# A change to a kernel

A Trainium2 kernel in Tile. Each change is traced through the code before it is run; then its result is given, and at the end why.

## The inputs

From the reference program:

~~~python
D_MODEL = 2048
BATCH = 1
SEQ = 256
DEPTH = 1
PLE_DIM = 256
MIX_WIDTH = D_MODEL
HG_KEY = 128
HG_VAL = 128
HG_WIDTH = MIX_WIDTH // 2
HG_HEADS = HG_WIDTH // HG_KEY
ATT_HEAD_DIM = 128
ATT_WIDTH = MIX_WIDTH - HG_WIDTH
ATT_HEADS = ATT_WIDTH // ATT_HEAD_DIM
DILATED_BRANCHES = ((128, 1), (512, 4), (2048, 16))
ATT_BLOCK = 128
CHUNK = 64
D_FF = 5632
CONV_WIDTH = 3
EPS = 1e-6
IN_SIZES = (HG_WIDTH, HG_WIDTH, HG_WIDTH, HG_WIDTH, ATT_WIDTH, ATT_WIDTH, ATT_WIDTH)
IN_COLS = sum(IN_SIZES)
MEM_LEN = 256
HEAD_DIM = 128
N_CONV_GROUPS = 4
CONV_W = N_CONV_GROUPS * HEAD_DIM
CONV_K = 31
N_FOX_HEADS = 8
FOX_W = N_FOX_HEADS * HEAD_DIM
N_MEM_HEADS = 4
MEM_W = N_MEM_HEADS * HEAD_DIM
MIX_W = CONV_W + FOX_W + MEM_W
Q_BLOCK = 128
FORGET_BIAS_INIT = 2.0
D_IN = 3 * CONV_W + 4 * FOX_W + N_FOX_HEADS + 2 * MEM_W
_drawn_inputs = setup_inputs
def setup_inputs(seed=0):
    out = dict(first_inputs(seed))
    for name, value in second_inputs(seed + 1).items():
        if name != "x":
            out[name + "_2"] = value
    return out
def setup_inputs(seed=0):
    import zlib
    import numpy as np
    out = dict(_drawn_inputs(seed))
    spreads = {}
    factors = {'conv_b': 3.489,
     'mem_2': 3.391,
     'norm_g_2': 4.972,
     'mem_norm_g_2': 8.0,
     'b_f_2': 64.0,
     'conv_b_2': 39.043,
     'conv_ln_g_2': 42.152,
     'conv_ln_b_2': 171.871,
     'w_mem_kv_2': 3.228}
    for name, (base, spread) in spreads.items():
        noise = np.random.default_rng([zlib.crc32(name.encode()), seed]).standard_normal(out[name].shape)
        drawn = base * np.exp(spread * noise) if base else spread * noise
        out[name] = __import__('jax').numpy.asarray(drawn.astype(out[name].dtype))
    for name, factor in factors.items():
        out[name] = (out[name] * factor).astype(out[name].dtype)
    return out
~~~

## The kernel

This version passes the check below. Parts that the changes do not touch are left out, as marked.

~~~python
from collections import deque
from contextlib import ExitStack
import numpy as np
import concourse.bass as bass
import concourse.tile as tile
from concourse import mybir
from concourse._compat import with_exitstack
F32 = mybir.dt.float32
F32R = mybir.dt.float32r
U32 = mybir.dt.uint32
AF = mybir.ActivationFunctionType
ALU = mybir.AluOpType
AX = mybir.AxisListType
T = 256
D = 2048
DFF = 5632
KT = 16
EPS = 1e-6
SCALE = 128.0 ** -0.5
NEG = -1.0e30
LEVELS = (1, 2, 4, 8, 16, 32, 64)
VECS = [
# ... lines 23 to 26 left out
VOFF = {}
# ... lines 28 to 31 left out
NVEC = _o
C_TRI, C_CAUS, C_LNC, C_LV = 0, 128, 256, 640
NCONST = 640 + 64 * len(LEVELS)
def constants():
    c = np.zeros((128, NCONST), np.float32)
    i = np.arange(128)
    c[:, C_TRI:C_TRI + 128] = i[:, None] <= i[None, :]
    c[:, C_CAUS:C_CAUS + 128] = np.where(i[None, :] <= i[:, None], 0.0, NEG)
    t = np.arange(256)
    d = t[:, None] - t[None, :]
    n = (d >= 0) * ((d <= 128) * 1.0 + ((d <= 512) & (d % 4 == 0)) + ((d <= 2048) & (d % 16 == 0)))
    lnc = np.where(n > 0, np.log(np.maximum(n, 1.0)), NEG).astype(np.float32)
    c[:, C_LNC:C_LNC + 128] = lnc[:128, :128]
    c[:, C_LNC + 128:C_LNC + 384] = lnc[128:]
    for n, L in enumerate(LEVELS):
        t = i[i // L % 2 == 1]
        c[:, C_LV + 64 * n:C_LV + 64 * (n + 1)] = (i[:, None] // (2 * L) == t // (2 * L)) & (i[:, None] // L % 2 == 0)
    return c
def selectors():
    c = np.zeros((8, 1024), np.float32)
    for h in range(8):
        c[h, 128 * h:128 * (h + 1)] = 1.0
    return c
@with_exitstack
def body(ctx: ExitStack, tc: tile.TileContext, A: dict, out: bass.AP):
    nc = tc.nc
    pe, dve, act, pool, sp = nc.tensor, nc.vector, nc.scalar, nc.gpsimd, nc.sync
    cp = ctx.enter_context(tc.tile_pool(name="cp", bufs=1))
    rp = ctx.enter_context(tc.tile_pool(name="rp", bufs=3))
    wp = ctx.enter_context(tc.tile_pool(name="wp", bufs=4))
    gp = ctx.enter_context(tc.tile_pool(name="gp", bufs=32))
    qp = ctx.enter_context(tc.tile_pool(name="qp", bufs=6))
    st = ctx.enter_context(tc.tile_pool(name="st", bufs=20))
    pm = ctx.enter_context(tc.tile_pool(name="pm", bufs=2, space=bass.MemoryType.PSUM))
    pb = ctx.enter_context(tc.tile_pool(name="pb", bufs=4, space=bass.MemoryType.PSUM))
    cst = cp.tile([128, NCONST], F32, name="cst")
    vec = cp.tile([128, NVEC], F32, name="vec")
    ones = cp.tile([128, 128], F32, name="ones")
    epst = cp.tile([128, 1], F32, name="epst")
    bft = cp.tile([8, 1], F32, name="bft")
    mkT = cp.tile([128, 4, T], F32, name="mkT")
    mv = cp.tile([128, 2, 512], F32, name="mv")
    ident = cp.tile([128, 128], F32, name="ident")
    wfl = cp.tile([128, KT, 8], F32, name="wfl")
    def V(name, i, n=1):
        return vec[:, VOFF[name] + i:VOFF[name] + i + n]
    def G(name, shape=(128, 4, T), dt=F32):
        return gp.tile(list(shape), dt, tag="s", name=name)
    def Q1(name, n=T):
        return qp.tile([128, n], F32, tag="q", name=name)
    def small(n, name="sm"):
        return st.tile([128, 16], F32, tag="sm", name=name)[:, 0:n]
    def PM(name, shape=(128, 4, T)):
        return pm.tile(list(shape), F32, tag="m", name=name)
    def PB(name, shape):
        return pb.tile(list(shape), F32, tag="b", name=name)
    def bc(ap, n, axis=1):
        return ap.unsqueeze(axis).to_broadcast([ap.shape[0], n, ap.shape[1]] if axis == 1 else [ap.shape[0], ap.shape[1], n])
    def f32(ap):
        return ap.bitcast(F32)
    class Pair:
        def __init__(self, name, shape=(128, 4, T)):
            self.hi, self.lo = G(name + "h", shape, F32R), G(name + "l", shape, F32R)
        def put(self, ix, src):
            act.copy(out=self.hi[ix], in_=src)
            dve.tensor_tensor(out=self.lo[ix], in0=src, in1=f32(self.hi[ix]), op=ALU.subtract)
        def put_scaled(self, ix, src, col):
            act.activation(out=self.hi[ix], in_=src, func=AF.Copy, scale=col)
            dve.scalar_tensor_tensor(out=self.lo[ix], in0=src, scalar=col, in1=f32(self.hi[ix]), op0=ALU.mult, op1=ALU.subtract)
    ALL = slice(None)
    chunks = deque()
    raws = deque()
    pieces = deque()
    def queue_cols(w, k_tiles, c0, order=None, n=512, per=4):
        starts = order if order is not None else range(0, k_tiles, per)
        for k0 in starts:
            nk = min(per, k_tiles - k0)
            chunks.append((w[k0 * 128:(k0 + nk) * 128, c0:c0 + n].rearrange("(k p) f -> p k f", p=128), nk, k0))
    def load():
        while chunks and len(raws) < 3:
            c = chunks.popleft()
            if callable(c):
                c()
                continue
            src, nk, k0 = c
            t = rp.tile([128, nk, 512], F32, tag="raw", name="raw")
            sp.dma_start(out=t, in_=src)
            raws.append([t, nk, k0, 0])
    def pump(ahead=3):
        while len(pieces) < ahead:
            load()
            if not raws:
                return
            t, nk, k0, at = raws[0]
            if len(chunks) + len(raws) <= KT // 4:
                hi, lo = G("lwh", (128, 2, 512), F32R), G("lwl", (128, 2, 512), F32R)
            else:
                hi = wp.tile([128, 2, 512], F32R, tag="hi", name="hi")
                lo = wp.tile([128, 2, 512], F32R, tag="lo", name="lo")
            n = min(2, nk - at)
            src = t[:, at:at + n, :]
            act.copy(out=hi[:, 0:n, :], in_=src)
            dve.tensor_tensor(out=lo[:, 0:n, :], in0=src, in1=f32(hi[:, 0:n, :]), op=ALU.subtract)
            pieces.append((hi, lo, k0 + at, n))
            raws[0][3] += n
            if raws[0][3] == nk:
                raws.popleft()
                load()
    def next_piece():
        pump(1)
        p = pieces.popleft()
        return p
    w_in, w_out, w_up, w_down = (A[n][0] for n in ("w_in", "w_out", "w_up", "w_down"))
    w_pe, w_pg, w_in2, w_pw = (A[n][0] for n in ("w_pe", "w_pg", "w_in_2", "w_conv_pw_2"))
    w_kv, w_out2 = A["w_mem_kv_2"][0], A["w_out_2"][0]
    HF, HQ, HI, HG, AQ, AK, AV = 1024, 0, 2048, 3072, 4096, 5120, 6144
    hT = [G(f"hT{j}") for j in range(4)]
    def load_x(a, b):
        chunks.append(lambda: sp.dma_start(out=hT[a // 4][:, a % 4:a % 4 + b - a, :], in_=A["xT"][:, a:b, :]))
    def load_const(t, name):
        chunks.append(lambda: sp.dma_start(out=t, in_=A[name]))
    for a, b in ((0, 1), (1, 2), (2, 4), (4, 8), (8, 12), (12, 16)):
        if a < 4:
            queue_cols(w_in, b, HF, (a,))
            load_x(a, b)
        else:
            load_x(a, b)
            queue_cols(w_in, b, HF, (a,))
    load_const(ident, "ident")
    chunks.append(lambda: sp.dma_start(out=vec[:, 16:], in_=A["vecs"][:, 16:]))
    load_const(cst, "consts")
    load_const(wfl, "w_fl")
    load_const(bft, "b_f_2")
    for c in (HQ, HI, HF + 512, HQ + 512, HI + 512, AQ, AK, AV, AQ + 512, AK + 512, AV + 512, HG, HG + 512):
        queue_cols(w_in, KT, c)
    KO = (8, 12, 0, 4)
    for g in range(4):
        queue_cols(w_out, KT, g * 512, KO)
    queue_cols(w_kv, KT, 0)
    queue_cols(w_kv, KT, 512)
    for j in range(11):
        queue_cols(w_up, KT, j * 512)
        queue_cols(w_up, KT, DFF + j * 512)
    for g in range(4):
        queue_cols(w_down, 44, g * 512)
    for g in range(4):
        queue_cols(w_pe, 2, g * 512)
    for g in range(4):
        queue_cols(w_pg, KT, g * 512)
    CA, CB, CG, FQ, FK, FV, FL, FG, MQ, MG = 0, 512, 1024, 1536, 2560, 3584, 4608, 4616, 5640, 6152
    ORDER2 = (CB, CA, FQ, FK, FV, FQ + 512, FK + 512, FV + 512, MQ, FG, CG, FG + 512, MG)
    for c in ORDER2:
        queue_cols(w_in2, KT, c)
    queue_cols(w_pw, 4, 0)
    YO = (4, 8, 12, 0)
    for g in range(4):
        queue_cols(w_out2, KT, g * 512, YO)
    lanes = (deque(), deque())
    def spawn(g, lane=0):
        lanes[lane].append(g)
        return g
    def step():
        for lane in lanes:
            for _ in range(len(lane)):
                g = lane.popleft()
                try:
                    next(g)
                    lane.append(g)
                    break
                except StopIteration:
                    continue
    def until(g, cond):
        while not cond():
            next(g)
    def join(*gs):
        for g in gs:
            while any(g in lane for lane in lanes):
                step()
    def fm(rhs, n_k=KT, need=None):
        ps = PM("fm")
        done = 0
        while done < n_k:
            hi, lo, k0, n = next_piece()
            if need is not None:
                need(k0)
            for kk in range(n):
                k = k0 + kk
                u, i = rhs[k // 4], k % 4
                for f in range(4):
                    fs = slice(f * 128, (f + 1) * 128)
                    pe.matmul(ps[:, f, :], lhsT=hi[:, kk, fs], rhs=u.hi[:, i, :], start=(done == 0 and f % 2 == 0),
                              stop=False, skip_group_check=True)
                    pe.matmul(ps[:, f, :], lhsT=hi[:, kk, fs], rhs=u.lo[:, i, :], start=False, stop=False,
                              skip_group_check=True)
                    pe.matmul(ps[:, f, :], lhsT=lo[:, kk, fs], rhs=u.hi[:, i, :], start=False, stop=(done == n_k - 1),
                              skip_group_check=True)
                done += 1
                if kk == 0:
                    pump()
                step()
        return ps
    def tm(lhs, n_k=KT, need=None):
        ps = PM("tm", (128, 2, 512))
        done = 0
        while done < n_k:
            hi, lo, k0, n = next_piece()
            if need is not None:
                need(k0)
            for kk in range(n):
                k = k0 + kk
                u, i = lhs[k // 4], k % 4
                for t in range(2):
                    ts = slice(t * 128, (t + 1) * 128)
                    pe.matmul(ps[:, t, :], lhsT=u.hi[:, i, ts], rhs=hi[:, kk, :], start=(done == 0), stop=False)
                    pe.matmul(ps[:, t, :], lhsT=u.hi[:, i, ts], rhs=lo[:, kk, :], start=False, stop=False)
                    pe.matmul(ps[:, t, :], lhsT=u.lo[:, i, ts], rhs=hi[:, kk, :], start=False, stop=(done == n_k - 1))
                done += 1
                if kk == 0:
                    pump()
                step()
        return ps
    def rms(ss, n, width, name):
        r = small(width, name)
        act.activation(out=r, in_=ss, func=AF.Sqrt, scale=1.0 / n, bias=epst[:, 0:1])
        dve.reciprocal(out=r, in_=r)
        return r
    def scaled(ps, rb, name):
        z = G(name)
        dve.tensor_tensor(out=z, in0=ps, in1=bc(rb, 4), op=ALU.mult)
        return z
    def token_scaled(ps, r, name):
        z = G(name, (128, 2, 512))
        for t in range(2):
            act.activation(out=z[:, t, :], in_=ps[:, t, :], func=AF.Copy, scale=r[:, t:t + 1])
        return z
    def row_to_col(rb, name):
        r = cp.tile([128, 2], F32, name=name)
        jk = Q1("jk")
        for t in range(2):
            ts = slice(t * 128, (t + 1) * 128)
            dve.tensor_tensor(out=jk[:, ts], in0=rb[:, ts], in1=ident, op=ALU.mult)
            dve.tensor_reduce(out=r[:, t:t + 1], in_=jk[:, ts], axis=AX.X, op=ALU.add)
        return r
    mixT = [None] * 4
    gates, on_t, hst = {}, {}, {}
    def hgrn(hh):
# ... lines 278 to 281 left out
        SD = G("SD", (128, 2, 4, 128))
        SO = G("SO", (128, 4, 128))
        Q = G("hQ")
# ... lines 285 to 323 left out
        ps = PB("sc", (128, 4, 128))
        for h in range(4):
            pe.matmul(ps[:, h, :], lhsT=k[:, h, 0:128], rhs=Q[:, h, 128:256], start=True, stop=True)
        act.copy(out=SO, in_=ps)
        yield
        yield
        ss = small(8, "hss")
# ... lines 331 to 349 left out
        on = G("on", (128, 2, 4, 128))
# ... lines 351 to 353 left out
        on_t[hh] = on
    def hgrn_out(hh):
        on, sg = on_t.pop(hh), gates.pop(hh)
        mx = Pair("mx")
# ... lines 358 to 371 left out
    def attend(qT, kT, v, score, dst, full=False):
# ... lines 373 to 376 left out
        for t, h0, n in units:
# ... lines 378 to 383 left out
            nm, sm = small(n, "nm"), small(n, "sm")
            dve.tensor_reduce(out=nm, in_=z, axis=AX.X, op=ALU.max, negate=True)
            yield
            for h in range(n):
                act.activation(out=z[:, h, :], in_=z[:, h, :], func=AF.Exp, bias=nm[:, h:h + 1], accum_out=sm[:, h:h + 1])
            yield
            dve.reciprocal(out=sm, in_=sm)
            dve.tensor_tensor(out=z, in0=z, in1=bc(sm, w, 2), op=ALU.mult)
            yield
            yield
            ts = slice(t * 128, (t + 1) * 128)
            nb = w // 128
            tp = PB("at", (128, n, nb, 128))
# ... lines 397 to 399 left out
            yield
            act.copy(out=P0[:, h0:h0 + n, ts], in_=tp[:, :, 0, :])
            if nb == 2:
                act.copy(out=P1[:, h0:h0 + n, ts] if full else P1[:, h0:h0 + n, :], in_=tp[:, :, 1, :])
        yield
        for p in range(2):
# ... lines 406 to 416 left out
    def qk(ps, qT, kT, t, h0, n, w, extra=None):
# ... lines 418 to 422 left out
    def dil_score(ps, z, qT, kT, t, h0, n, w):
        qk(ps, qT, kT, t, h0, n, w)
        m = cst[:, C_LNC:C_LNC + 128] if t == 0 else cst[:, C_LNC + 128:C_LNC + 384]
        return lambda: dve.scalar_tensor_tensor(out=z, in0=ps, scalar=SCALE, in1=bc(m, n), op0=ALU.mult, op1=ALU.add)
    def mem_score(ps, z, qT, kT, t, h0, n, w):
        qk(ps, qT, kT, t, h0, n, w)
        return lambda: act.activation(out=z, in_=ps, func=AF.Copy, scale=SCALE)
    def evac_group(ps, M, ss, g, add=False):
        if len(M) <= g:
            M.append(G("M", (128, 2, 512)))
        for t in range(2):
            o = M[g][:, t, :]
            if add:
                dve.tensor_tensor(out=o, in0=ps[:, t, :], in1=o, op=ALU.add)
                jk = G("junk", (128, 512))
                act.activation(out=jk, in_=o, func=AF.Square, accum_out=ss[:, 4 * t + g:4 * t + g + 1])
            else:
                dve.tensor_copy(out=o, in_=ps[:, t, :])
                act.activation(out=ps[:, t, :], in_=o, func=AF.Square, accum_out=ss[:, 4 * t + g:4 * t + g + 1])
    def rms_b(ps, n, name):
        r = Q1(name)
        act.activation(out=r, in_=ps, func=AF.Sqrt, scale=1.0 / n, bias=epst[:, 0:1])
        dve.reciprocal(out=r, in_=r)
        return r
    def boundary(M, ss, post, hT, after, slack=0):
        s2 = small(2, "bs")
        dve.tensor_reduce(out=s2, in_=ss.rearrange("p (t g) -> p t g", g=4), axis=AX.X, op=ALU.add)
        r = rms(s2, D, 2, "br")
        def scale(c):
            dve.tensor_scalar(out=M[c][:, 0, :], in0=M[c][:, 0, :], scalar1=r[:, 0:1], scalar2=None, op0=ALU.mult)
            act.activation(out=M[c][:, 1, :], in_=M[c][:, 1, :], func=AF.Copy, scale=r[:, 1:2])
        def products(c, b):
            ps = PB("bd", (128, 2, T))
            for a in range(2):
                cs = slice((2 * b + a) * 128, (2 * b + a + 1) * 128)
                for t in range(2):
                    pe.transpose(out=ps[:, a, t * 128:(t + 1) * 128], in_=M[c][:, t, cs], identity=ident)
            return ps
        scale(0)
        for _ in range(3 + slack):
            yield
        for c in range(4):
            for b in range(2):
                ps = products(c, b)
                if b == 0 and c < 3:
                    scale(c + 1)
                yield
                for a in range(2):
                    i = 2 * b + a
                    h = hT[c][:, i, :]
                    dve.scalar_tensor_tensor(out=h, in0=ps[:, a, :], scalar=V(post, 4 * c + i), in1=h, op0=ALU.mult, op1=ALU.add)
                for _ in range(slack):
                    yield
                after(c, b)
                if slack:
                    yield
    def squares(src, have, done):
        tot = None
        for j in range(4):
            while len(have) <= j:
                yield
            sq = G("sq")
            pool.tensor_tensor(out=sq, in0=src[j], in1=src[j], op=ALU.mult)
            if tot is not None:
                pool.tensor_tensor(out=tot, in0=tot, in1=sq, op=ALU.add)
            else:
                tot = sq
            yield
            yield
        pool.tensor_tensor(out=tot[:, 0:2, :], in0=tot[:, 0:2, :], in1=tot[:, 2:4, :], op=ALU.add)
        for _ in range(5):
            yield
        acc = PB("acc", (128, T))
        for a in range(2):
            pe.matmul(acc, lhsT=ones, rhs=tot[:, a, :], start=(a == 0), stop=(a == 1))
        done.append(rms_b(acc, D, "rb"))
    with tc.manual_schedule():
        act.dma_start(out=vec[:, 0:16], in_=A["vecs"][:, 0:16])
        load()
        uT = [Pair(f"uT{j}") for j in range(4)]
        dve.memset(ones, 1.0)
        dve.memset(epst, EPS)
        act.copy(out=epst, in_=epst)
        ready = []
        def start():
            for k in range(KT):
                uT[k // 4].put_scaled((ALL, k % 4, ALL), hT[k // 4][:, k % 4, :], V("ln_mix_pre", k))
                ready.append(k)
                yield
        rbs = []
        g = spawn(start())
        until(g, lambda: ready)
        pump(2)
        ps = fm(uT, need=lambda k0: until(g, lambda: len(ready) > min(k0 + 1, 15)))
        sqg = spawn(squares(hT, ready, rbs), 1)
        ps2 = fm(uT)
        join(sqg)
        rb1 = rbs[0]
        r1 = row_to_col(rb1, "r1")
        lbe = small(16, "lbe")
        lg = V("lb_logits", 0, 8)
        lb, omlb = cp.tile([128, 8], F32, name="lb"), cp.tile([128, 8], F32, name="omlb")
        dve.tensor_tensor(out=lbe[:, 0:8], in0=lg, in1=lg, op=ALU.subtract)
        act.activation(out=lbe[:, 0:8], in_=lbe[:, 0:8], func=AF.Exp)
        dve.reciprocal(out=lbe[:, 8:16], in_=lbe[:, 0:8])
        dve.tensor_tensor(out=lbe[:, 8:16], in0=lbe[:, 8:16], in1=lbe[:, 0:8], op=ALU.mult)
        dve.tensor_tensor(out=lb, in0=lbe[:, 8:16], in1=lbe[:, 8:16], op=ALU.subtract)
        dve.tensor_scalar(out=omlb, in0=lb, scalar1=-1.0, scalar2=1.0, op0=ALU.mult, op1=ALU.add)
        hg = []
        for hh in range(2):
            z = scaled(fm(uT) if hh else ps, rb1, "hf")
            act.activation(out=z, in_=z, func=AF.Sigmoid)
            for h in range(4):
                c = 4 * hh + h
                dve.tensor_scalar(out=z[:, h, :], in0=z[:, h, :], scalar1=omlb[:, c:c + 1], scalar2=lb[:, c:c + 1],
                                  op0=ALU.mult, op1=ALU.add)
            hst[hh, "f"] = z
            z = scaled(fm(uT) if hh else ps2, rb1, "hq")
            ps = ps2 = None
            act.activation(out=z, in_=z, func=AF.Silu)
            hst[hh, "q"] = z
            hst[hh, "v"] = token_scaled(tm(uT), r1, "hv")
            join(*hg)
            hg.append(spawn(hgrn(hh)))
        def dst1(i):
            def dst(o, p):
                if mixT[i] is None:
                    mixT[i] = Pair("mx")
                mixT[i].put((ALL, slice(2 * p, 2 * p + 2), ALL), o)
            return dst
        at = []
        for hh in range(2):
            qT = scaled(fm(uT), rb1, "aq")
            kT = scaled(fm(uT), rb1, "ak")
            v = token_scaled(tm(uT), r1, "av")
            join(*hg, *at)
            at.append(spawn(attend(qT, kT, v, dil_score, dst1(2 + hh))))
            del qT, kT, v
        og = []
        for hh in range(2):
            z = scaled(fm(uT), rb1, "hg")
            act.activation(out=z, in_=z, func=AF.Silu)
            gates[hh] = z
            og.append(spawn(hgrn_out(hh)))
        del uT, z
        mem = {}
        def memory():
            m_t = [G("memt") for _ in range(4)]
            for c in range(4):
                pool.dma_start(out=m_t[c], in_=A["memT"][:, 4 * c:4 * c + 4, :])
            mT = []
            yield
            have, done = [], []
            sq = spawn(squares(m_t, have, done), 1)
            for c in range(4):
                mT.append(Pair("mT"))
                for i in range(4):
                    mT[c].put_scaled((ALL, i, ALL), m_t[c][:, i, :], V("mem_norm_g_2", 4 * c + i))
                    yield
                    yield
                have.append(c)
            mem["T"] = mT
            while not done:
                yield
            mem["rb"] = done[0]
            mem["r"] = row_to_col(done[0], "rm")
        def mixed_need(k0):
            if k0 // 4 >= 2:
                join(at[k0 // 4 - 2])
            else:
                join(og[k0 // 4])
        M = []
        ss = small(8, "mss")
# ... lines 596 to 601 left out
        uT = [None] * 4
        ready = []
        def after_b(c, b):
# ... lines 605 to 608 left out
            if b:
                ready.append(c)
        g = spawn(boundary(M, ss, "ln_mix_post", hT, after_b, 1))
        rbs = []
        step()
        sqg = spawn(squares(hT, ready, rbs), 1)
        dve.tensor_tensor(out=mkT, in0=fm(mem["T"]), in1=bc(mem["rb"], 4), op=ALU.mult)
        ps = tm(mem["T"])
        for t in range(2):
            act.activation(out=mv[:, t, :], in_=ps[:, t, :], func=AF.Copy, scale=mem["r"][:, t:t + 1])
        join(g)
        del M, ps
        mem.clear()
        gT = []
        def up(s, half, j, br):
            y = G("upc")
            for f in range(4):
                c = 44 * half + 4 * j + f
                act.activation(out=y[:, f, :], in_=s[:, f, :], func=AF.Identity, scale=V("conv_w", 176 + c),
                               bias=V("conv_b", c))
                yield
                dve.scalar_tensor_tensor(out=y[:, f, 1:], in0=s[:, f, 0:T - 1], scalar=V("conv_w", 88 + c),
                                         in1=y[:, f, 1:], op0=ALU.mult, op1=ALU.add)
                dve.scalar_tensor_tensor(out=y[:, f, 2:], in0=s[:, f, 0:T - 2], scalar=V("conv_w", c),
                                         in1=y[:, f, 2:], op0=ALU.mult, op1=ALU.add)
                yield
            if half == 0:
                act.activation(out=y, in_=y, func=AF.Gelu_apprx_tanh)
                br.append(y)
            else:
                yield
                dve.tensor_tensor(out=br[0], in0=br[0], in1=y, op=ALU.mult)
                gT.append(br[0])
        ug = None
        for j in range(11):
            br = []
            for half in range(2):
                ps = fm(uT)
                join(sqg)
                s = scaled(ps, rbs[0], "up")
                if ug is not None:
                    join(ug)
                ug = spawn(up(s, half, j, br))
                del s
        del uT, br
        pp = {}
        def embed():
            p_t = G("p", (128, 2, T))
            pool.dma_start(out=p_t, in_=A["pT"])
            for _ in range(8):
                yield
            pp["T"] = Pair("pT", (128, 2, T))
            pp["T"].put((ALL, ALL, ALL), p_t)
        pairs = []
        def split():
            for j in range(11):
                if j == 10:
                    join(ug)
                q = Pair("gp")
                for b in range(2):
                    q.put((ALL, slice(2 * b, 2 * b + 2), ALL), gT[j][:, 2 * b:2 * b + 2, :])
                    if b:
                        pairs.append(q)
                        gT[j] = None
                    yield
        sg = spawn(split())
        M = []
        ss = small(8, "yss")
        for g in range(4):
            if g == 2:
                eg = spawn(embed())
            evac_group(tm(pairs, 44, lambda k0: until(sg, lambda: len(pairs) > k0 // 4)), M, ss, g)
        join(eg)
        pairs = None
        hP = [None] * 4
        ready = []
        def after_c(c, b):
            if b == 0:
                hP[c] = Pair("hP")
            hP[c].put((ALL, slice(2 * b, 2 * b + 2), ALL), hT[c][:, 2 * b:2 * b + 2, :])
            if b:
                ready.append(c)
        g = boundary(M, ss, "ln_ffn_post", hT, after_c)
        next(g)
        peT = []
        for j in range(4):
            t = G("peT")
            act.copy(out=t, in_=fm([pp["T"]], n_k=2))
            peT.append(t)
            if j == 0:
                spawn(g)
        pp.clear()
        del M, t
        uT = [None] * 4
        u3 = []
        def embedded(ps, j):
            sg = G("sg")
            uT[j] = Pair("uT")
            for b in range(2):
                bs = slice(2 * b, 2 * b + 2)
                act.activation(out=sg[:, bs, :], in_=ps[:, bs, :], func=AF.Sigmoid)
                dve.tensor_tensor(out=sg[:, bs, :], in0=sg[:, bs, :], in1=peT[j][:, bs, :], op=ALU.mult)
                dve.tensor_tensor(out=hT[j][:, bs, :], in0=sg[:, bs, :], in1=hT[j][:, bs, :], op=ALU.add)
                yield
                for i in (2 * b, 2 * b + 1):
# ... lines 714 to 716 left out
        rbs = []
# ... lines 718 to 723 left out
        ps = fm(uT, need=lambda k0: until(hg3, lambda: len(u3) > k0 // 4))
        del hP, peT
        ps2 = fm(uT)
# ... lines 727 to 747 left out
        def conv():
# ... lines 749 to 782 left out
            for f in range(4):
                act.activation(out=c[:, f, :], in_=c[:, f, :], func=AF.Silu, scale=V("conv_ln_g_2", f),
                               bias=V("conv_ln_b_2", f))
                if f % 2:
                    yield
            hst["conv"] = Pair("cP")
            for b in range(2):
                bs = slice(2 * b, 2 * b + 2)
                hst["conv"].put((ALL, bs, ALL), c[:, bs, :])
                yield
        cg = spawn(conv(), 1)
        tg = spawn(token_major())
        sel = G("sel", (8, 1024))
        pool.dma_start(out=sel, in_=A["sel"])
        nbias = {}
        def forget():
            wl = Pair("wfl", (128, KT, 8))
            wl.put((ALL, ALL, ALL), wfl)
            s8 = G("selr", (8, 1024), F32R)
            act.copy(out=s8, in_=sel)
            yield
            yield
            ps = PB("fl", (8, T))
            for k in range(KT):
                u, i = uT[k // 4], k % 4
                pe.matmul(ps, lhsT=wl.hi[:, k, :], rhs=u.hi[:, i, :], start=(k == 0), stop=False)
                pe.matmul(ps, lhsT=wl.hi[:, k, :], rhs=u.lo[:, i, :], start=False, stop=False)
                pe.matmul(ps, lhsT=wl.lo[:, k, :], rhs=u.hi[:, i, :], start=False, stop=(k == KT - 1))
                if k % 4 == 3:
                    yield
            lz, le = Q1("lz")[0:8, :], Q1("le")[0:8, :]
            dve.tensor_tensor(out=lz, in0=ps, in1=rb3[0:8, :], op=ALU.mult)
            dve.tensor_scalar(out=lz, in0=lz, scalar1=bft[:, 0:1], scalar2=None, op0=ALU.add)
            act.activation(out=le, in_=lz, func=AF.Abs)
            act.activation(out=le, in_=le, func=AF.Exp, scale=-1.0)
            act.activation(out=le, in_=le, func=AF.Ln, bias=1.0)
            yield
            dve.tensor_scalar(out=lz, in0=lz, scalar1=-1.0, scalar2=0.0, op0=ALU.mult, op1=ALU.max)
            dve.tensor_tensor(out=lz, in0=lz, in1=le, op=ALU.add)
            yield
            for n in range(8):
                L = 1 << n
                v = lz.rearrange("p (n a l) -> p n a l", a=2, l=L)
                dve.tensor_tensor(out=v[:, :, 1, :], in0=v[:, :, 1, :], in1=bc(v[:, :, 0, L - 1], L, 2), op=ALU.add)
                if n % 4 == 3:
                    yield
            c = Pair("nc", (8, T))
            c.put((ALL, ALL), lz)
            yield
            yield
            caus = cst[:, C_CAUS:C_CAUS + 128]
            for hh in range(2):
                b0, b1 = G("nb0", (128, 4, 128)), G("nb1")
                for p in range(2):
                    ps = PB("nb", (128, 2, T))
                    for a in range(2):
                        h = 4 * hh + 2 * p + a
                        for part in (c.hi, c.lo):
                            pe.matmul(ps[:, a, :], lhsT=s8[:, 128 * h:128 * (h + 1)], rhs=part, start=(part is c.hi),
                                      stop=(part is c.lo))
                    yield
                    hs = slice(2 * p, 2 * p + 2)
                    act.copy(out=b1[:, hs, 0:128], in_=ps[:, :, 0:128])
                    dve.tensor_tensor(out=b0[:, hs, :], in0=ps[:, :, 0:128], in1=bc(caus, 2), op=ALU.add)
                    dve.tensor_tensor(out=b1[:, hs, 128:256], in0=ps[:, :, 128:256], in1=bc(caus, 2), op=ALU.add)
                    yield
                nbias[hh] = (b0, b1)
        fg = spawn(forget())
        def fox_score(hh):
            def score(ps, z, qT, kT, t, h0, n, w):
                qk(ps, qT, kT, t, h0, n, w)
                b = nbias[hh][t][:, h0:h0 + n, :]
                return lambda: dve.tensor_tensor(out=z, in0=ps, in1=b, op=ALU.add)
            return score
        of = {}
        def dst2(key):
            def dst(o, p):
                if key not in of:
                    of[key] = G("of")
                act.copy(out=of[key][:, 2 * p:2 * p + 2, :], in_=o)
            return dst
        at = []
        for hh in range(2):
# ... lines 866 to 874 left out
        join(at[0])
        at.append(spawn(attend(mq, mkT, mv, mem_score, dst2("mem"), full=True)))
        del mq
        def gate(ps, key, i):
            z = scaled(ps, rb3, "gz")
            act.activation(out=z, in_=z, func=AF.Silu)
            yield
            o = of.pop(key)
            yT[i] = Pair("yT")
            for b in range(2):
                bs = slice(2 * b, 2 * b + 2)
                dve.tensor_tensor(out=z[:, bs, :], in0=z[:, bs, :], in1=o[:, bs, :], op=ALU.mult)
                yT[i].put((ALL, bs, ALL), z[:, bs, :])
                yield
        yg = {}
        join(tg)
        for key, i in ((0, 1), (1, 2), ("mem", 3)):
            if i == 2:
                zc = scaled(fm(uT), rb3, "cg")
                act.activation(out=zc, in_=zc, func=AF.Silu)
            ps = fm(uT)
            join(at[i - 1])
            yg[i] = spawn(gate(ps, key, i))
        join(cg)
        ps = fm([hst.pop("conv")], n_k=4)
        dve.tensor_tensor(out=zc, in0=ps, in1=zc, op=ALU.mult)
        def conv_out(z):
            yT[0] = Pair("yT")
            yield
            for b in range(2):
                bs = slice(2 * b, 2 * b + 2)
                yT[0].put((ALL, bs, ALL), z[:, bs, :])
                yield
        yg[0] = spawn(conv_out(zc))
        del zc, cu, sel
        del uT
        gf = [G("gf", (128, 1024)) for _ in range(2)]
        for hf in range(2):
            pool.dma_start(out=gf[hf], in_=A["final_g_2"][hf * 1024:(hf + 1) * 1024].partition_broadcast(128))
        ss = small(8, "oss")
        def evac_out(ps, g, t):
            o = h3t[g][:, t, :]
            dve.tensor_tensor(out=o, in0=ps[:, t, :], in1=o, op=ALU.add)
            act.activation(out=ps[:, t, :], in_=o, func=AF.Square, accum_out=ss[:, 4 * t + g:4 * t + g + 1])
            dve.tensor_tensor(out=o, in0=o, in1=gf[g // 2][:, (g % 2) * 512:(g % 2 + 1) * 512], op=ALU.mult)
        def finish(t):
            s1 = small(1, "fs")
            dve.tensor_reduce(out=s1, in_=ss[:, 4 * t:4 * t + 4], axis=AX.X, op=ALU.add)
            r = rms(s1, D, 1, "fr")
            for g in range(4):
                o = h3t[g][:, t, :]
                if g % 2:
                    act.activation(out=o, in_=o, func=AF.Copy, scale=r[:, 0:1])
                else:
                    dve.tensor_scalar(out=o, in0=o, scalar1=r[:, 0:1], scalar2=None, op0=ALU.mult)
                sp.dma_start(out=out[0, t * 128:(t + 1) * 128, g * 512:(g + 1) * 512], in_=o)
        for g in range(3):
            ps = tm(yT, need=lambda k0: join(yg[k0 // 4]))
            for t in range(2):
                evac_out(ps, g, t)
        ps = PM("tm", (128, 2, 512))
        last = []
        for t in range(2):
            ts = slice(t * 128, (t + 1) * 128)
            for n in range(KT // 2):
                if t == 0:
                    last.append(next_piece())
                hi, lo, k0, _ = last[n]
                for kk in range(2):
                    u, i = yT[(k0 + kk) // 4], (k0 + kk) % 4
                    pe.matmul(ps[:, t, :], lhsT=u.hi[:, i, ts], rhs=hi[:, kk, :], start=(n + kk == 0), stop=False)
                    pe.matmul(ps[:, t, :], lhsT=u.hi[:, i, ts], rhs=lo[:, kk, :], start=False, stop=False)
                    pe.matmul(ps[:, t, :], lhsT=u.lo[:, i, ts], rhs=hi[:, kk, :], start=False, stop=(n == 7 and kk == 1))
                pump()
            evac_out(ps, 3, t)
            finish(t)
_INS = ["w_in", "w_out", "w_up", "w_down", "w_pe", "w_pg", "w_in_2", "b_f_2", "w_conv_pw_2",
        "w_mem_kv_2", "w_out_2", "final_g_2"]
def kernel(**inputs):
    import concourse.bacc as _bacc
    from concourse.bass_utils import run_bass_kernel_spmd as _run
    nc = _bacc.Bacc("TRN2", target_bir_lowering=False, num_devices=1)
    data = {n: np.ascontiguousarray(inputs[n]) for n in _INS}
    data["b_f_2"] = data["b_f_2"].reshape(8, 1)
    data["vecs"] = np.ascontiguousarray(
        np.concatenate([np.asarray(inputs[n]).reshape(-1, 128) for n, _ in VECS], axis=0).T)
    for n, src in (("xT", "x"), ("memT", "mem_2"), ("pT", "p")):
        a = np.asarray(inputs[src]).reshape(T, -1)
        data[n] = np.ascontiguousarray(a.T.reshape(-1, 128, T).transpose(1, 0, 2))
    data["consts"] = constants()
    data["sel"] = selectors()
    data["ident"] = np.eye(128, dtype=np.float32)
    fl = data["w_in_2"][0, :, 4608:4616]
    data["w_fl"] = np.ascontiguousarray(fl.reshape(KT, 128, 8).transpose(1, 0, 2))
    arrays, A = {}, {}
    for n, a in data.items():
        arrays[f"in_{n}"] = a
        A[n] = nc.dram_tensor(f"in_{n}", a.shape, mybir.dt.from_np(a.dtype), kind="ExternalInput").ap()
    out = nc.dram_tensor("out_0", (1, T, D), F32, kind="ExternalOutput").ap()
    with tile.TileContext(nc) as tc:
        body(tc, A, out)
    r = _run(nc, [arrays], core_ids=[0])
    return r.results[0]["out_0"]
~~~

## The check

Each version is built for the chip and then run in the instruction-level simulator with its race detector on. The run must end, and the outputs must be finite and agree with the reference within bounds. A version can fail by a data race, a semaphore race, a deadlock, NaN or inf, wrong values, a read of memory that it has not written, or a refusal by the build. The simulator fills memory that was never written with NaN and refuses most reads of bytes that still belong to an earlier tile. Tile gives a tile its slot at its first write; tiles of one tag take their slots in the order in which the code first writes them, while other ready work may be reordered; a deadlock over slots is found when the kernel is built. The race detector takes semaphore waits and drains, with what follows from them, as order. Queue order serves between TensorE's matmuls and transposes, except in the row-tile case below; on another engine it does not order a compute instruction's write after an earlier compute instruction's read, whatever the distance. It also counts as data races, when nothing orders them, two engines on one PSUM bank and 32-partition quadrant, reads included; two matmuls from different row tiles of one tiling mode into one bank and quadrant; and two Pool instructions in which different Q7 cores both read or both write the same 16 partitions, the cores being counted from each operand's start partition. A wait on an engine's compute instruction covers its earlier compute instructions. Most reads of SBUF or PSUM bytes last written under another tensor's name are refused, padding included.

## Change 1, to the kernel above

~~~diff
--- before.py
+++ after.py
@@ -58,8 +58,8 @@
     pe, dve, act, pool, sp = nc.tensor, nc.vector, nc.scalar, nc.gpsimd, nc.sync
     cp = ctx.enter_context(tc.tile_pool(name="cp", bufs=1))
     rp = ctx.enter_context(tc.tile_pool(name="rp", bufs=3))
-    wp = ctx.enter_context(tc.tile_pool(name="wp", bufs=4))
-    gp = ctx.enter_context(tc.tile_pool(name="gp", bufs=32))
+    wp = ctx.enter_context(tc.tile_pool(name="wp", bufs=5))
+    gp = ctx.enter_context(tc.tile_pool(name="gp", bufs=30))
     qp = ctx.enter_context(tc.tile_pool(name="qp", bufs=6))
     st = ctx.enter_context(tc.tile_pool(name="st", bufs=20))
     pm = ctx.enter_context(tc.tile_pool(name="pm", bufs=2, space=bass.MemoryType.PSUM))
@@ -90,11 +90,15 @@
     def f32(ap):
         return ap.bitcast(F32)
     class Pair:
-        def __init__(self, name, shape=(128, 4, T)):
+        def __init__(self, name, shape=(128, 4, T), one=False):
+            if one:
+                both = G(name, (128, 2) + tuple(shape[1:]), F32R)
+                self.hi, self.lo = both[:, 0], both[:, 1]
+                return
             self.hi, self.lo = G(name + "h", shape, F32R), G(name + "l", shape, F32R)
-        def put(self, ix, src):
+        def put(self, ix, src, eng=dve):
             act.copy(out=self.hi[ix], in_=src)
-            dve.tensor_tensor(out=self.lo[ix], in0=src, in1=f32(self.hi[ix]), op=ALU.subtract)
+            eng.tensor_tensor(out=self.lo[ix], in0=src, in1=f32(self.hi[ix]), op=ALU.subtract)
         def put_scaled(self, ix, src, col):
             act.activation(out=self.hi[ix], in_=src, func=AF.Copy, scale=col)
             dve.scalar_tensor_tensor(out=self.lo[ix], in0=src, scalar=col, in1=f32(self.hi[ix]), op0=ALU.mult, op1=ALU.subtract)
@@ -102,11 +106,11 @@
     chunks = deque()
     raws = deque()
     pieces = deque()
-    def queue_cols(w, k_tiles, c0, order=None, n=512, per=4):
-        starts = order if order is not None else range(0, k_tiles, per)
-        for k0 in starts:
-            nk = min(per, k_tiles - k0)
-            chunks.append((w[k0 * 128:(k0 + nk) * 128, c0:c0 + n].rearrange("(k p) f -> p k f", p=128), nk, k0))
+    def queue_cols(w, c0, order=None, part=None):
+        w = w[c0 // 512]
+        for k in order if order is not None else range(w.shape[0]):
+            a, b = part or (0, w.shape[2] // 512)
+            chunks.append((w[k, :, a * 512:b * 512].rearrange("p (k f) -> p k f", f=512), b - a, 4 * k + a))
     def load():
         while chunks and len(raws) < 3:
             c = chunks.popleft()
@@ -117,7 +121,7 @@
             t = rp.tile([128, nk, 512], F32, tag="raw", name="raw")
             sp.dma_start(out=t, in_=src)
             raws.append([t, nk, k0, 0])
-    def pump(ahead=3):
+    def pump(ahead=4):
         while len(pieces) < ahead:
             load()
             if not raws:
@@ -141,9 +145,9 @@
         pump(1)
         p = pieces.popleft()
         return p
-    w_in, w_out, w_up, w_down = (A[n][0] for n in ("w_in", "w_out", "w_up", "w_down"))
-    w_pe, w_pg, w_in2, w_pw = (A[n][0] for n in ("w_pe", "w_pg", "w_in_2", "w_conv_pw_2"))
-    w_kv, w_out2 = A["w_mem_kv_2"][0], A["w_out_2"][0]
+    w_in, w_out, w_up, w_down = (A[n] for n in ("w_in", "w_out", "w_up", "w_down"))
+    w_pe, w_pg, w_in2, w_pw = (A[n] for n in ("w_pe", "w_pg", "w_in_2", "w_conv_pw_2"))
+    w_kv, w_out2 = A["w_mem_kv_2"], A["w_out_2"]
     HF, HQ, HI, HG, AQ, AK, AV = 1024, 0, 2048, 3072, 4096, 5120, 6144
     hT = [G(f"hT{j}") for j in range(4)]
     def load_x(a, b):
@@ -152,40 +156,40 @@
         chunks.append(lambda: sp.dma_start(out=t, in_=A[name]))
     for a, b in ((0, 1), (1, 2), (2, 4), (4, 8), (8, 12), (12, 16)):
         if a < 4:
-            queue_cols(w_in, b, HF, (a,))
+            queue_cols(w_in, HF, (0,), (a, b))
             load_x(a, b)
         else:
             load_x(a, b)
-            queue_cols(w_in, b, HF, (a,))
+            queue_cols(w_in, HF, (a // 4,))
     load_const(ident, "ident")
     chunks.append(lambda: sp.dma_start(out=vec[:, 16:], in_=A["vecs"][:, 16:]))
     load_const(cst, "consts")
     load_const(wfl, "w_fl")
     load_const(bft, "b_f_2")
     for c in (HQ, HI, HF + 512, HQ + 512, HI + 512, AQ, AK, AV, AQ + 512, AK + 512, AV + 512, HG, HG + 512):
-        queue_cols(w_in, KT, c)
-    KO = (8, 12, 0, 4)
+        queue_cols(w_in, c)
+    KO = (2, 3, 0, 1)
     for g in range(4):
-        queue_cols(w_out, KT, g * 512, KO)
-    queue_cols(w_kv, KT, 0)
-    queue_cols(w_kv, KT, 512)
+        queue_cols(w_out, g * 512, KO)
+    queue_cols(w_kv, 0)
+    queue_cols(w_kv, 512)
     for j in range(11):
-        queue_cols(w_up, KT, j * 512)
-        queue_cols(w_up, KT, DFF + j * 512)
+        queue_cols(w_up, j * 512)
+        queue_cols(w_up, DFF + j * 512)
     for g in range(4):
-        queue_cols(w_down, 44, g * 512)
+        queue_cols(w_down, g * 512)
     for g in range(4):
-        queue_cols(w_pe, 2, g * 512)
+        queue_cols(w_pe, g * 512)
     for g in range(4):
-        queue_cols(w_pg, KT, g * 512)
-    CA, CB, CG, FQ, FK, FV, FL, FG, MQ, MG = 0, 512, 1024, 1536, 2560, 3584, 4608, 4616, 5640, 6152
+        queue_cols(w_pg, g * 512)
+    CA, CB, CG, FQ, FK, FV, FG, MQ, MG = 0, 512, 1024, 1536, 2560, 3584, 4608, 5632, 6144
     ORDER2 = (CB, CA, FQ, FK, FV, FQ + 512, FK + 512, FV + 512, MQ, FG, CG, FG + 512, MG)
     for c in ORDER2:
-        queue_cols(w_in2, KT, c)
-    queue_cols(w_pw, 4, 0)
-    YO = (4, 8, 12, 0)
+        queue_cols(w_in2, c)
+    queue_cols(w_pw, 0)
+    YO = (1, 2, 3, 0)
     for g in range(4):
-        queue_cols(w_out2, KT, g * 512, YO)
+        queue_cols(w_out2, g * 512, YO)
     lanes = (deque(), deque())
     def spawn(g, lane=0):
         lanes[lane].append(g)
@@ -389,8 +393,8 @@
             yield
             dve.reciprocal(out=sm, in_=sm)
             dve.tensor_tensor(out=z, in0=z, in1=bc(sm, w, 2), op=ALU.mult)
-            yield
-            yield
+            for _ in range(4):
+                yield
             ts = slice(t * 128, (t + 1) * 128)
             nb = w // 128
             tp = PB("at", (128, n, nb, 128))
@@ -459,7 +463,7 @@
                     pe.transpose(out=ps[:, a, t * 128:(t + 1) * 128], in_=M[c][:, t, cs], identity=ident)
             return ps
         scale(0)
-        for _ in range(3 + slack):
+        for _ in range(4 if slack else 1):
             yield
         for c in range(4):
             for b in range(2):
@@ -476,13 +480,15 @@
                 after(c, b)
                 if slack:
                     yield
-    def squares(src, have, done):
+    def squares(src, have, done, drop=False):
         tot = None
         for j in range(4):
             while len(have) <= j:
                 yield
             sq = G("sq")
             pool.tensor_tensor(out=sq, in0=src[j], in1=src[j], op=ALU.mult)
+            if drop:
+                src[j] = None
             if tot is not None:
                 pool.tensor_tensor(out=tot, in0=tot, in1=sq, op=ALU.add)
             else:
@@ -513,12 +519,8 @@
         g = spawn(start())
         until(g, lambda: ready)
         pump(2)
+        sqg = spawn(squares(hT, ready, rbs), 1)
         ps = fm(uT, need=lambda k0: until(g, lambda: len(ready) > min(k0 + 1, 15)))
-        sqg = spawn(squares(hT, ready, rbs), 1)
-        ps2 = fm(uT)
-        join(sqg)
-        rb1 = rbs[0]
-        r1 = row_to_col(rb1, "r1")
         lbe = small(16, "lbe")
         lg = V("lb_logits", 0, 8)
         lb, omlb = cp.tile([128, 8], F32, name="lb"), cp.tile([128, 8], F32, name="omlb")
@@ -528,6 +530,9 @@
         dve.tensor_tensor(out=lbe[:, 8:16], in0=lbe[:, 8:16], in1=lbe[:, 0:8], op=ALU.mult)
         dve.tensor_tensor(out=lb, in0=lbe[:, 8:16], in1=lbe[:, 8:16], op=ALU.subtract)
         dve.tensor_scalar(out=omlb, in0=lb, scalar1=-1.0, scalar2=1.0, op0=ALU.mult, op1=ALU.add)
+        ps2 = fm(uT)
+        join(sqg)
+        rb1 = rbs[0]
         hg = []
         for hh in range(2):
             z = scaled(fm(uT) if hh else ps, rb1, "hf")
@@ -541,6 +546,8 @@
             ps = ps2 = None
             act.activation(out=z, in_=z, func=AF.Silu)
             hst[hh, "q"] = z
+            if hh == 0:
+                r1 = row_to_col(rb1, "r1")
             hst[hh, "v"] = token_scaled(tm(uT), r1, "hv")
             join(*hg)
             hg.append(spawn(hgrn(hh)))
@@ -567,20 +574,24 @@
         del uT, z
         mem = {}
         def memory():
-            m_t = [G("memt") for _ in range(4)]
-            for c in range(4):
+            m_t, list_m, mT, have, done = [], [], [], [], []
+            def fetch(c):
+                m_t.append(G("memt"))
+                list_m.append(m_t[c])
                 pool.dma_start(out=m_t[c], in_=A["memT"][:, 4 * c:4 * c + 4, :])
-            mT = []
-            yield
-            have, done = [], []
-            sq = spawn(squares(m_t, have, done), 1)
+            fetch(0)
+            yield
+            sq = spawn(squares(list_m, have, done, True), 1)
             for c in range(4):
                 mT.append(Pair("mT"))
+                have.append(c)
                 for i in range(4):
                     mT[c].put_scaled((ALL, i, ALL), m_t[c][:, i, :], V("mem_norm_g_2", 4 * c + i))
-                    yield
-                    yield
-                have.append(c)
+                    if i == 1 and c < 3:
+                        fetch(c + 1)
+                    yield
+                    yield
+                m_t[c] = None
             mem["T"] = mT
             while not done:
                 yield
@@ -619,6 +630,14 @@
         join(g)
         del M, ps
         mem.clear()
+        pT = Pair("pT", (128, 2, T), True)
+        def embed():
+            p_t = G("p", (128, 2, T))
+            pool.dma_start(out=p_t, in_=A["pT"])
+            for _ in range(8):
+                yield
+            pT.put((ALL, ALL, ALL), p_t)
+        spawn(embed())
         gT = []
         def up(s, half, j, br):
             y = G("upc")
@@ -651,14 +670,6 @@
                 ug = spawn(up(s, half, j, br))
                 del s
         del uT, br
-        pp = {}
-        def embed():
-            p_t = G("p", (128, 2, T))
-            pool.dma_start(out=p_t, in_=A["pT"])
-            for _ in range(8):
-                yield
-            pp["T"] = Pair("pT", (128, 2, T))
-            pp["T"].put((ALL, ALL, ALL), p_t)
         pairs = []
         def split():
             for j in range(11):
@@ -675,17 +686,14 @@
         M = []
         ss = small(8, "yss")
         for g in range(4):
-            if g == 2:
-                eg = spawn(embed())
             evac_group(tm(pairs, 44, lambda k0: until(sg, lambda: len(pairs) > k0 // 4)), M, ss, g)
-        join(eg)
         pairs = None
         hP = [None] * 4
         ready = []
         def after_c(c, b):
             if b == 0:
                 hP[c] = Pair("hP")
-            hP[c].put((ALL, slice(2 * b, 2 * b + 2), ALL), hT[c][:, 2 * b:2 * b + 2, :])
+            hP[c].put((ALL, slice(2 * b, 2 * b + 2), ALL), hT[c][:, 2 * b:2 * b + 2, :], pool)
             if b:
                 ready.append(c)
         g = boundary(M, ss, "ln_ffn_post", hT, after_c)
@@ -693,11 +701,12 @@
         peT = []
         for j in range(4):
             t = G("peT")
-            act.copy(out=t, in_=fm([pp["T"]], n_k=2))
+            act.copy(out=t, in_=fm([pT], n_k=2))
             peT.append(t)
             if j == 0:
                 spawn(g)
-        pp.clear()
+            step()
+        del pT
         del M, t
         uT = [None] * 4
         u3 = []
@@ -796,7 +805,7 @@
         pool.dma_start(out=sel, in_=A["sel"])
         nbias = {}
         def forget():
-            wl = Pair("wfl", (128, KT, 8))
+            wl = Pair("wfl", (128, KT, 8), True)
             wl.put((ALL, ALL, ALL), wfl)
             s8 = G("selr", (8, 1024), F32R)
             act.copy(out=s8, in_=sel)
@@ -884,6 +893,7 @@
             for b in range(2):
                 bs = slice(2 * b, 2 * b + 2)
                 dve.tensor_tensor(out=z[:, bs, :], in0=z[:, bs, :], in1=o[:, bs, :], op=ALU.mult)
+                yield
                 yT[i].put((ALL, bs, ALL), z[:, bs, :])
                 yield
         yg = {}
@@ -914,8 +924,8 @@
         ss = small(8, "oss")
         def evac_out(ps, g, t):
             o = h3t[g][:, t, :]
-            dve.tensor_tensor(out=o, in0=ps[:, t, :], in1=o, op=ALU.add)
-            act.activation(out=ps[:, t, :], in_=o, func=AF.Square, accum_out=ss[:, 4 * t + g:4 * t + g + 1])
+            dve.tensor_tensor(out=o, in0=ps, in1=o, op=ALU.add)
+            act.activation(out=ps, in_=o, func=AF.Square, accum_out=ss[:, 4 * t + g:4 * t + g + 1])
             dve.tensor_tensor(out=o, in0=o, in1=gf[g // 2][:, (g % 2) * 512:(g % 2 + 1) * 512], op=ALU.mult)
         def finish(t):
             s1 = small(1, "fs")
@@ -931,10 +941,10 @@
         for g in range(3):
             ps = tm(yT, need=lambda k0: join(yg[k0 // 4]))
             for t in range(2):
-                evac_out(ps, g, t)
-        ps = PM("tm", (128, 2, 512))
+                evac_out(ps[:, t, :], g, t)
         last = []
         for t in range(2):
+            ps = PM("tm", (128, 1, 512))
             ts = slice(t * 128, (t + 1) * 128)
             for n in range(KT // 2):
                 if t == 0:
@@ -942,20 +952,31 @@
                 hi, lo, k0, _ = last[n]
                 for kk in range(2):
                     u, i = yT[(k0 + kk) // 4], (k0 + kk) % 4
-                    pe.matmul(ps[:, t, :], lhsT=u.hi[:, i, ts], rhs=hi[:, kk, :], start=(n + kk == 0), stop=False)
-                    pe.matmul(ps[:, t, :], lhsT=u.hi[:, i, ts], rhs=lo[:, kk, :], start=False, stop=False)
-                    pe.matmul(ps[:, t, :], lhsT=u.lo[:, i, ts], rhs=hi[:, kk, :], start=False, stop=(n == 7 and kk == 1))
+                    pe.matmul(ps[:, 0, :], lhsT=u.hi[:, i, ts], rhs=hi[:, kk, :], start=(n + kk == 0), stop=False)
+                    pe.matmul(ps[:, 0, :], lhsT=u.hi[:, i, ts], rhs=lo[:, kk, :], start=False, stop=False)
+                    pe.matmul(ps[:, 0, :], lhsT=u.lo[:, i, ts], rhs=hi[:, kk, :], start=False, stop=(n == 7 and kk == 1))
                 pump()
-            evac_out(ps, 3, t)
+            evac_out(ps[:, 0, :], 3, t)
             finish(t)
-_INS = ["w_in", "w_out", "w_up", "w_down", "w_pe", "w_pg", "w_in_2", "b_f_2", "w_conv_pw_2",
-        "w_mem_kv_2", "w_out_2", "final_g_2"]
+_WEIGHTS = ["w_in", "w_out", "w_up", "w_down", "w_pe", "w_pg", "w_in_2", "w_conv_pw_2", "w_mem_kv_2", "w_out_2"]
+def blocks(w, starts):
+    rows = w.shape[0]
+    per = min(512, rows)
+    out = np.empty((len(starts), rows // per, 128, per // 128, 512), w.dtype)
+    for i, c in enumerate(starts):
+        out[i] = w[:, c:c + 512].reshape(rows // per, per // 128, 128, 512).transpose(0, 2, 1, 3)
+    return out.reshape(len(starts), rows // per, 128, per * 4)
 def kernel(**inputs):
     import concourse.bacc as _bacc
     from concourse.bass_utils import run_bass_kernel_spmd as _run
     nc = _bacc.Bacc("TRN2", target_bir_lowering=False, num_devices=1)
-    data = {n: np.ascontiguousarray(inputs[n]) for n in _INS}
-    data["b_f_2"] = data["b_f_2"].reshape(8, 1)
+    data = {}
+    for n in _WEIGHTS:
+        w = np.asarray(inputs[n])[0]
+        skip = 8 if n == "w_in_2" else 0
+        data[n] = blocks(w, [c if c < 4608 else c + skip for c in range(0, w.shape[1] - skip, 512)])
+    data["final_g_2"] = np.ascontiguousarray(inputs["final_g_2"])
+    data["b_f_2"] = np.asarray(inputs["b_f_2"]).reshape(8, 1)
     data["vecs"] = np.ascontiguousarray(
         np.concatenate([np.asarray(inputs[n]).reshape(-1, 128) for n, _ in VECS], axis=0).T)
     for n, src in (("xT", "x"), ("memT", "mem_2"), ("pT", "p")):
@@ -964,7 +985,7 @@
     data["consts"] = constants()
     data["sel"] = selectors()
     data["ident"] = np.eye(128, dtype=np.float32)
-    fl = data["w_in_2"][0, :, 4608:4616]
+    fl = np.asarray(inputs["w_in_2"])[0, :, 4608:4616]
     data["w_fl"] = np.ascontiguousarray(fl.reshape(KT, 128, 8).transpose(1, 0, 2))
     arrays, A = {}, {}
     for n, a in data.items():
~~~

### Trace

1. The diff in order.
   - `wp` goes from 4 to 5 slots (tags `hi`, `lo`), `gp` from 32 to 30 (tag `s`).
   - `Pair` gains `one=True` (one tile, two halves) and `put` gains `eng`.
   - `queue_cols` indexes pre-blocked weights, and `pump` runs 4 ahead.
   - Column constants and K orders change.
   - `attend` gets two more yields; the `boundary` waits change.
   - `squares` gets `drop`. Its first use moves before the first `fm`; the `lbe` block and `row_to_col` move too.
   - `memory` fetches one tile at a time. `embed` moves before the up stage with a one-tile `pT`.
   - `after_c` uses `pool` for the low half. A `step()` joins the `peT` loop.
   - `wl` becomes a one-tile pair. `gate` gets one yield.
   - `evac_out` takes an AP, and the last group uses a `PM` tile of (128,1,512) per `t`.
   - The host builds `blocks`.

2. SBUF space. `hi` and `lo` are 2*512*4 = 4096 B each, so one more slot of each adds 8192 B. A `gp` slot is 4*256*4 = 4096 B, so two fewer free 8192 B. `pT` as (128,2,2,256) is 4096 B and `wl` as (128,2,16,8) is 1024 B, neither above the slot size. The total does not move.

3. Host layout. For `w_in`, `per` is 512, the reshape is (4,4,128,512) and the transpose gives (block,128,k,512). The last axis is 4*512 = 2048 = `per * 4`. The device reads `w[k, :, a*512:b*512]` as `p (k f)`, with `k0 = 4*k + a`.
   - For (2,4): columns 1024 to 2048, nk 2, k0 2, as before.
   - `w_pe` has 256 rows: `per` 256, last axis 1024, nk 2.
   - `w_down`: 5632/512 = 11 row blocks, last k0 40.
   - `w_up`: `DFF//512` = 11, so block 11+j.
   - `w_in_2` has 6664 columns; less 8 that is 13 blocks. `c + skip` maps 4608, 5632, 6144 to 4616, 5640, 6152, the old FG, MQ, MG.
   - KO (2,3,0,1) gives k0 8, 12, 0, 4, and YO likewise.
   
   The values agree.

4. Does `squares` read `hT` before its load exists? `have` is `ready`, which counts k, so `len(have) <= j` lets j=1 pass after only two slices. The DMA must have been issued by then.
   - The first `load()` issues w0, x0, w1, x1, w2-3 and stops at three raws.
   - `pump(2)` makes piece 0 and loads x(2,4), x(4,8), w4-7. It then makes piece 1 and loads x(8,12), w8-11.
   - In `fm`, the first `pump()` at k=0 drains w2-3 and loads x(12,16) before the first `step()`.
   - So every `hT` load is issued before the first Pool multiply, which waits for its DMA through the tile dependency.
   
   The loose count costs only Pool waiting.

5. The moved `lbe` block reads `V("lb_logits")`, part of the `vec` load queued after w12-15. By the end of the first `fm`, w12-15 has left `raws`, so `load()` has gone past `ident`, `vec` and `consts` to the HQ chunks. The writers precede the reader. `row_to_col` still precedes the first `token_scaled`, its first use.

6. `pump(4)` against five `wp` slots. Four pieces wait; one is popped and its first `kk` runs; `pump()` refills to four. Live: 4 + 1 = 5. The piece before has had its last matmul traced already. A pump needing a slot waits only on earlier matmuls, so there is no cycle.

7. `memory`. `fetch(0)` precedes the `squares` spawn. `have.append(c)` comes after `fetch(c)`, so `src[c]` exists. `src[j] = None` clears `list_m`, while the scaling reads `m_t[c]`, cleared only after i=3. `fetch(c+1)` at i=1 precedes its reader. The Pool DMA that fills a tile waits on the accesses of the slot's earlier holder, reads and writes alike.

8. Slots of `gp` in the down stage. Eleven `gp` pairs take 22, `hT` 4, `pT` 1. During g=3, M has 3: 22+4+1+3 = 30, exactly the limit. The fourth M tile makes 31 if the pairs still count.
   - `evac_group(tm(...))` writes M[3] after the last matmul of g=3, the final reader of every pair, while `pairs = None` stands after that.
   - The question is whether a slot frees after its last accessor or when the Python name goes. In the passing code `nbias` keeps four tiles until the end: no printed line clears it, and `at[1]` is still reading after its loop. Counted by name, the tail would hold h3t 4 + gf 2 + yT 8 + lwh/lwl 16 + nbias 4 = 34, above the old 32.
   - So release follows the last accessor. M[3] then waits on matmuls already ahead of it.
   
   30 of 30 fits with nothing to spare.

9. The g=0 trip of that stage. At the last split, 20 pair tiles, the last pair's 2, `gT[10]` 1, `hT` 4 and `pT` 1 make 28, with no M yet. In the up stage: `hT` 4, `uT` 8, `gT` 9, `br[0]`, y, two s tiles and `pT` make 26. `embed`'s `p` is transient. All are below 30.

10. The tail. `len(chunks) + len(raws) <= 4` first holds at the last group's first chunk: 8 pieces, 16 `gp` tiles. With h3t 4, yT 8 and gf 2 that is 30. `gf[0]` is last read at g=1, so 29 while the later pieces fill. Every gate is joined during g=0, so no gate tile is left.

11. The last group's PSUM. `pm` has two slots of two banks. (128,1,512) is one bank in a slot of its own, with `start` at n+kk=0 clearing its own bank. t=0 takes the slot not held by g=2, t=1 the other after its evacuation. `evac_out(ps[:, 0, :], 3, t)` passes [128,512], matching `o`. ACT's square into `ps` follows DVE's read through the dependency on that tile.

12. Pool as `eng`. Its operands are `hT` (SBUF), `hi` as fp32 (SBUF) and `lo` as fp32r (SBUF), so the Trainium skill's bar on GPSIMD touching PSUM is not met. All start at partition 0, so each Q7 core keeps its own 16 partitions. `hi` comes from ACT, and Tile adds that wait. The page does not say more about an fp32r output on Pool; nothing printed forbids it.

13. One-tile pairs. `both[:, 0]` and `both[:, 1]` have shape (128,2,T). ACT writes half 0 and DVE half 1; the matmul reads `hi[:, i, :]` and `lo[:, i, :]` for i = 0, 1, both written. For `wl`, all 16 k are written before the 8-column reads. `embed` is spawned before the up stage and stepped by 22 `fm` calls of 16 steps, so its `put` is traced long before `fm([pT])`, although the join is gone.

14. Yield changes only move instructions within traced order. `next(g)` runs `scale(0)`, and the transposes depend on it through M. The middle stages with `attend`, `hgrn`, `conv` and `token_major` are partly left out, so their `gp` peak against 30 cannot be totalled.

15. Weighing. No wrong index, unordered access or unwritten read was found. The riskiest new demand is the 30-slot limit in the down stage, closed by `evac_group(tm(pairs, 44, ...))`, which puts M[3]'s first write after the pairs' last matmul. The residual risk is a slot cycle in the unseen attention stages. The forecast is a pass.

Verdict before the run: it passes the check (chance of passing: 70 in 100).

### Result

The version passed the check.

## Why change 1 passed

A near version deadlocked:

~~~text
DeadlockException: Deadlock detected!
Tile M_11106 (needed by I-11107, InstTensorCopy from kernel.py::444) is waiting for a slot of tag 's' of pool 'gp' (bufs=28); all of that tag's slots are held by M_10726, gph_10272, gph_10298, gph_10341, gph_10384, gph_10427, gph_10469, gph_10492, gph_10516, gph_10538, gph_10562, gph_10584, gpl_10273, gpl_10299, gpl_10342, gpl_10385, gpl_10428, gpl_10470, gpl_10493, gpl_10517, gpl_10539, gpl_10563, gpl_10585, hT0_88, hT1_89, hT2_90, hT3_91, pT_4795.
[cut]
~~~

From that version to this one (the hunks that bear on the fault; 18 others are left out):

~~~diff
--- before.py
+++ after.py
@@ -59,6 +59,6 @@
     cp = ctx.enter_context(tc.tile_pool(name="cp", bufs=1))
     rp = ctx.enter_context(tc.tile_pool(name="rp", bufs=3))
-    wp = ctx.enter_context(tc.tile_pool(name="wp", bufs=4))
-    gp = ctx.enter_context(tc.tile_pool(name="gp", bufs=28))
+    wp = ctx.enter_context(tc.tile_pool(name="wp", bufs=5))
+    gp = ctx.enter_context(tc.tile_pool(name="gp", bufs=30))
     qp = ctx.enter_context(tc.tile_pool(name="qp", bufs=6))
     st = ctx.enter_context(tc.tile_pool(name="st", bufs=20))
~~~

The near version stopped in the down projection. All four `evac_group(tm(pairs, 44, ...` passes reread every pair, so 22 `gp` tiles stay live beside four `hT` and `pT`: 27. `M[0]`, `M[1]` and `M[2]` bring that to 30, exactly `bufs=30`. `M[3]` would be the 31st, but its first write follows the last matmuls that read the pairs, so their slots free first.

The near version had `bufs=28`. Its message lists the holders: one M, eleven `gph`, eleven `gpl`, four `hT` and `pT`, 28 in all, and the tile waiting is the second M. The pairs are still needed by the g=2 and g=3 matmuls. `pm` has two slots: with g=1 not yet copied out and g=2 in the other, g=3 has nowhere to accumulate, so the pairs never free. `M[0]`, `hT` and `pT` wait for later code. Of the two printed lines that differ, the one on tag `s` is `gp`'s `bufs`, 28 against 30; `wp` holds other tags. By the same count `M[2]` would be the tile that waits at 29, but `M[1]` would then have emptied g=1's PSUM slot for g=3, so this argument does not settle whether 29 deadlocks (not run).

The rule comes from the message and from Tile's way of giving a slot at first write: a tag's slot frees only after its holder's accesses. The cycle is found in the build, so nothing of the near version reaches a chip.

The trace in hindsight. The forecast was right. Step 8 decided it: 22+4+1+3 = 30, with `M[3]` first written after the pairs' last reader. The near message confirms the same kinds of holders, with one M held in place of three.

The pass settles step 8's question: `pairs = None` stands after the loop, so release by Python name would have needed 31 slots of 30. It also closes, for the build and the simulator only, step 12's doubt about Pool writing the fp32r half, and, at the build, step 14's unseen `gp` peak.

Step 14 rested on left-out lines. Step 8's tail sum of 34 and step 10's 30 take `h3t` as four tiles, whose allocation is not printed.

To carry over. When a change alters a pool's `bufs`, count the tiles of that tag live at each first write in a stage whose operands are reread by several passes, and check that the write needing the last slot comes no earlier than the release it depends on.
